# A change to a kernel

A Trainium2 kernel in Tile. Each change is traced through the code before it is run; then its result is given, and at the end why.

## The inputs

From the reference program:

~~~python
D_MODEL = 1024
BATCH = 1
SEQ = 1024
DEPTH = 1
HEAD_DIM = 64
A_Q_HEADS = 8
A_KV_HEADS = 2
A_WIDTH = A_Q_HEADS * HEAD_DIM
A_KV_WIDTH = A_KV_HEADS * HEAD_DIM
WINDOW = 128
BLOCK = 128
B_WIDTH = 256
B_BLOCKS = 4
B_BLOCK_DIM = B_WIDTH // B_BLOCKS
CONV_WIDTH = 4
LRU_C = 8.0
C_HEADS = 4
C_WIDTH = C_HEADS * HEAD_DIM
DECAY_RANK = 32
AICL_RANK = 32
VRES_RANK = 16
C_SHIFT_WIDTH = 3 * C_WIDTH + DECAY_RANK + AICL_RANK
GN_EPS = 64e-5
D_MIX = A_WIDTH + B_WIDTH + C_WIDTH
SPLIT_SIZES = (A_WIDTH, A_KV_WIDTH, A_KV_WIDTH, A_WIDTH,
               B_WIDTH, B_WIDTH,
               C_SHIFT_WIDTH, C_WIDTH)
D_IN = sum(SPLIT_SIZES)
LN_EPS = 1e-5
ALPHA = (2 * DEPTH) ** 0.25
BETA = (8 * DEPTH) ** -0.25
_first_inputs = first_inputs
_narrow_inputs = first_inputs
DEPTH_2 = 2
N_A = DEPTH_2 // 2
N_B = DEPTH_2 - N_A
N_META = 16
POOL_WINDOWS = (2, 4, 8, 16)
N_POOL_GROUPS = len(POOL_WINDOWS)
POOL_GROUP_DIM = D_MODEL // N_POOL_GROUPS
N_HEADS = 8
QK_NOPE_DIM = 128
def setup_inputs(seed=0):
    out = dict(first_inputs(seed))
    for name, value in second_inputs(seed + 1).items():
        if name != "x":
            out[name + "_2"] = value
    return out
def setup_inputs(seed=0):
    import zlib
    import numpy as np
    out = dict(_drawn_inputs(seed))
    spreads = {}
    factors = {'attn_sinks': 3.326,
     'meta_tokens_2': 3.48,
     'a_norm_2': 3.158,
     'a_scale_2': 3.119,
     'b_norm_2': 8.0,
     'b_q_norm_2': 8.0,
     'kv_norm_2': 8.0,
     'kv_lat_norm_2': 8.0,
     'router_g_bias_2': 22.047,
     'router_e_bias_2': 6.861}
    for name, (base, spread) in spreads.items():
        noise = np.random.default_rng([zlib.crc32(name.encode()), seed]).standard_normal(out[name].shape)
        drawn = base * np.exp(spread * noise) if base else spread * noise
        out[name] = __import__('jax').numpy.asarray(drawn.astype(out[name].dtype))
    for name, factor in factors.items():
        out[name] = (out[name] * factor).astype(out[name].dtype)
    return out
~~~

## The kernel

This version passes the check below. Parts that the changes do not touch are left out, as marked.

~~~python
import itertools
import numpy as np
from contextlib import ExitStack
import concourse.bacc as bacc
import concourse.bass as bass
import concourse.tile as tile
from concourse import mybir
from concourse._compat import with_exitstack
from concourse.bass_utils import run_bass_kernel_spmd
F32 = mybir.dt.float32
F32R = mybir.dt.float32r
BF16 = mybir.dt.bfloat16
I32 = mybir.dt.int32
AF = mybir.ActivationFunctionType
ALU = mybir.AluOpType
AX = mybir.AxisListType
PSUM = bass.MemoryType.PSUM
DRAM = bass.MemoryType.DRAM
D = 1024
S = 1024
NMETA = 16
L = S + NMETA
NT = 9
NE = 32
FE = 256
BIG = 1048576.0
EPS = 1e-6
def rows_of(i):
    return NMETA if i == 0 else 128
def tok0(i):
    return 0 if i == 0 else NMETA + 128 * (i - 1)
BASE_CONST = (("upper", 128), ("tok1", 4 * NT), ("valid", 2 * NT), ("iota", 128))
VECTORS = (("rwkv_w0", 2), ("rwkv_a0", 2), ("rwkv_kk", 2), ("rwkv_ka", 2), ("rwkv_gn_w", 2), ("rwkv_gn_b", 2), ("conv_b", 2),
# ... lines 34 to 74 left out
def moe_rows(lay):
    return (L, 0) if lay == 0 else (S, NMETA)
class Ctx:
    pass
def setup(K, ctx, cst):
    nc, tc = K.nc, K.tc
    K.const = ctx.enter_context(tc.tile_pool(name="const", bufs=1))
    K.small = K.moec = K.work = K.wring = None
    K.dram = ctx.enter_context(tc.tile_pool(name="dram", bufs=1, space=DRAM))
    K.ident = K.const.tile([128, 128], F32, name="ident")
    nc.scalar.dma_start(K.ident, cst["ident"])
    vec = K.const.tile([128, sum(n for _, n in VECTORS)], F32, name="vec")
    nc.scalar.dma_start(vec, K.A["vec"])
    K.vec = {}
    o = 0
    for name, n in VECTORS:
        K.vec[name] = vec[:, o:o + n]
        o += n
    K.vec["conv_w"] = K.vec["conv_w"].rearrange("p (q w) -> p q w", q=2)
    base = K.const.tile([128, sum(n for _, n in BASE_CONST)], F32, name="base")
# ... lines 95 to 99 left out
    K.upper_b = K.const.tile([128, 128], BF16, name="upper_b")
    nc.vector.tensor_copy(K.upper_b, K.upper)
    K.ones_b = K.const.tile([128, 128], BF16, name="ones_b")
    nc.vector.memset(K.ones_b, 1.0)
    K.mhalf = K.const.tile([128, 1], F32, name="mhalf")
    nc.vector.memset(K.mhalf, -0.5)
    K.rank8 = K.const.tile([128, 8], F32, name="rank8")
    nc.vector.tensor_scalar(K.rank8, K.iota[:, 0:8], -1.0, 8.0, op0=ALU.mult, op1=ALU.add)
    K.rank4 = K.rank8[:, 4:8]
    K.hn_d = [K.dram.tile([moe_rows(l)[0], D], F32, name=f"hn_d{l}") for l in range(2)]
    K.h_d = [K.dram.tile([S, D], F32, name=f"h_d{l}") for l in range(2)]
    K.y_d = [K.dram.tile([2 * moe_rows(l)[0], D], F32, name=f"y_d{l}") for l in range(2)]
CH = 32
NCH = S // CH
HC = 0.5 * float(np.exp(-0.5))
ALPHA = 2.0 ** 0.25
C_Q, C_K, C_V, C_GA, C_XB, C_GB, C_C, C_GC = 0, 512, 640, 768, 1280, 1536, 1792, 2624
FIRST_CONST = (("bones", 128), ("scanm", 256), ("maskg", 128), ("maskw", 256))
# ... lines 118 to 137 left out
def mm3(nc, out, l, r, start=True, stop=True):
    nc.tensor.matmul(out, lhsT=l[0], rhs=r[0], start=start, stop=False)
    nc.tensor.matmul(out, lhsT=l[0], rhs=r[1], start=False, stop=False)
    nc.tensor.matmul(out, lhsT=l[1], rhs=r[0], start=False, stop=stop)
def split(nc, src, hi, lo, scale=None):
    if scale is None:
        nc.scalar.activation(hi, src, AF.Copy)
    else:
        nc.scalar.activation(hi, src, AF.Copy, scale=scale)
    if scale is None:
        nc.vector.tensor_tensor(lo, src, hi.bitcast(F32), op=ALU.subtract)
    else:
        nc.vector.scalar_tensor_tensor(lo, src, scale, hi.bitcast(F32), op0=ALU.mult, op1=ALU.subtract)
GAPS = 1.0, 1.4, 0.5
URGENT = 0
SPLIT_FIRST = 100
class Weave:
    def __init__(w):
        w.t, w.streams, w.n = 0.0, [], 0
    def add(w, prio, gen, wait=0.0):
        w.n += 1
        w.streams.append([prio, w.n, w.t + wait, gen])
        w.streams.sort(key=lambda x: x[:2])
    def run(w, until):
        while not until():
            late = []
            for s in list(w.streams):
                if s[2] > w.t + 1e-6:
                    late.append(s[2])
                    continue
                try:
# ... lines 169 to 179 left out
class First:
    def __init__(f, K, cst):
        f.K = K
# ... lines 183 to 187 left out
        t = c.tile([128, n], F32, name="cfirst")
# ... lines 189 to 194 left out
        hb = c.tile([128, 6, 2], F32, name="vhb")
# ... lines 196 to 198 left out
        sp = c.tile([128, 2, 2], F32, name="vsp")
# ... lines 200 to 206 left out
        f.e12 = c.tile([128, 1], F32, name="e12")
        nc.vector.memset(f.e12, 1e-12)
        d = K.dram
        f.d_in = d.tile([5, 256, S], F32, name="d_in")
        f.d_op = d.tile([5, 256, S], F32, name="d_op")
        f.d_n = d.tile([4, NCH, 32, 32], F32, name="d_n")
        f.d_z = d.tile([4, NCH, 32, 32], F32, name="d_z")
    def load_x(f):
        nc, K = f.nc, f.K
# ... lines 216 to 218 left out
        for i in range(8):
            x = f.io.tile([128, D], F32, name="x_in", tag="x_in", bufs=4)
            nc.sync.dma_start(x, f.A["x"][0, i * 128:(i + 1) * 128, :])
            for a in range(2):
                tp = f.ps.tile([128, 4, 128], F32, name="tpx", tag=("tpp", "rg")[a])
# ... lines 224 to 230 left out
    def wload(f, cols):
        nc = f.nc
        raw = f.wp.tile([128, 8, 128], F32, name="wraw", tag="wraw", bufs=1)
        m = 0
        for c0, n in cols:
            nc.sync.dma_start(raw[:, :, m:m + n], f.A["w_in"][0][:, c0:c0 + n].rearrange("(j p) c -> p j c", p=128))
            m += n
        hi = f.wp.tile([128, 8, 128], F32R, name="whi", tag="whi", bufs=2)
        lo = f.wp.tile([128, 8, 128], F32R, name="wlo", tag="wlo", bufs=2)
        nc.scalar.activation(hi[:, :, :m], raw[:, :, :m], AF.Copy)
        f.lo_eng.tensor_tensor(lo[:, :, :m], raw[:, :, :m], hi[:, :, :m].bitcast(F32), op=ALU.subtract)
        return hi, lo, m
    def mtiles(f, items):
        nc = f.nc
        nxt = f.wload(items[0][0])
        for k, (cols, make, ready) in enumerate(items):
# ... lines 247 to 252 left out
            for h in range(2):
                while f.have_x < 4 * h + 4 or ready is not None and not ready(h):
                    yield None
                ps = f.ps.tile([128, 512], F32, name="pm", tag="acc", bufs=2)
# ... lines 257 to 264 left out
    def shifted(f, B, mucol, m, then):
        nc, v = f.nc, f.v
        cs = B.tile([128, S + 1], F32, name="cs", tag="cs", bufs=1)
        nc.gpsimd.memset(cs[:, 0:1], 0.0)
        def sink(h, ps):
            nc.scalar.activation(cs[:m, 1 + h * 512:513 + h * 512], ps, AF.Copy)
            if h:
                d = B.tile([128, S], F32, name="csd", tag="csd", bufs=1)
                nc.gpsimd.tensor_tensor(d[:m], cs[:m, 0:S], cs[:m, 1:S + 1], op=ALU.subtract)
                xs = B.tile([128, S], F32, name="xs", tag="xs", bufs=2)
                nc.vector.scalar_tensor_tensor(xs[:m], d[:m], v["mu"][:m, mucol:mucol + 1], cs[:m, 1:S + 1], op0=ALU.mult,
                                               op1=ALU.add)
                then(xs)
        return sink
    def c_items(f, B):
        nc = f.nc
        def low(wl):
            nc.scalar.activation(wl[0:32], wl[0:32], AF.Tanh)
            x3 = [B.tile([96, S], F32R, name=f"x3{i}", bufs=1) for i in range(2)]
            for i, x in enumerate(x3):
                r, o = slice(32 * i, 32 * i + 32), slice(32 - 32 * i, 64 - 32 * i)
                nc.scalar.activation(x[r], wl[r], AF.Copy)
                nc.vector.tensor_tensor(x[o], wl[r], x[r].bitcast(F32), op=ALU.subtract)
                nc.gpsimd.tensor_copy(x[64:96], wl[r])
            f.W.add(1, f.low_rank(B, x3), 12.0)
        items = [([(C_C + 768, 64)], lambda: f.shifted(B, 6, 64, low), None)]
        for n, c0, m0 in ((2, 256, 2), (3, 0, 0), (4, 512, 4)):
            for q in range(2):
                def put(xs, n=n, q=q):
                    nc.scalar.dma_start(f.d_in[n, q * 128:(q + 1) * 128, :], xs)
                items.append(([(C_C + c0 + q * 128, 128)], lambda q=q, m0=m0, put=put: f.shifted(B, m0 + q, 128, put), None))
        return items
    def low_rank(f, B, x3):
        nc, v = f.nc, f.v
        w3 = B.tile([96, 2, 256], F32R, name="w3", bufs=1)
        raw = B.tile([96, 2, 256], F32, name="w2", bufs=1)
# ... lines 301 to 304 left out
        for i in range(2):
            for q in range(2):
                o = B.tile([128, S], F32, name="wo", tag="xs", bufs=2)
                for h in range(2):
                    ps = f.ps.tile([128, 512], F32, name="pw", tag=("sc", "oo")[h])
# ... lines 310 to 319 left out
    def prep(f, P, u):
        nc, K, v = f.nc, f.K, f.v
        ts = slice(u * 256, (u + 1) * 256)
        W = [128, 2, 256]
        T = lambda n, b=1: P.tile(W, F32, name="p_" + n, tag="p_" + n, bufs=b)
        bc = lambda n: v[n][:, :, None].to_broadcast(W)
        dr = lambda d, i, j: d[i:j, :, ts].rearrange("n (q p) t -> p n q t", p=128)
        l3 = P.tile([128, 3, 2, 256], F32, name="l3", tag="l3", bufs=2)
        l2 = P.tile([128, 2, 2, 256], F32, name="l2", tag="l2", bufs=1)
# ... lines 329 to 337 left out
        sq = P.tile(W, F32, name="p_sq", tag="p_w", bufs=3)
        nc.scalar.activation(sq, kk, AF.Square)
        yield 0.0, 6.0
        ps = f.ps.tile([128, 512], F32, name="pk", tag="rs")
# ... lines 342 to 345 left out
        t = P.tile(W, F32, name="p_t", tag="p_w", bufs=3)
# ... lines 347 to 352 left out
        ps = f.ps.tile([128, 512], F32, name="pb", tag="rs")
# ... lines 354 to 360 left out
        e = P.tile(W, F32, name="p_e", tag="p_w", bufs=3)
# ... lines 362 to 365 left out
        e2 = P.tile(W, F32, name="p_e2", tag="p_w", bufs=3)
# ... lines 367 to 370 left out
        e3 = P.tile(W, F32, name="p_e3", tag="p_w", bufs=3)
# ... lines 372 to 377 left out
        pn = f.ps.tile([128, 8, 32], F32, name="pn", tag="rc")
# ... lines 379 to 385 left out
        n1 = P.tile([128, 8, 32], F32, name="n1", tag="n1", bufs=1)
# ... lines 387 to 391 left out
    def solve(f, P):
        nc = f.nc
        n = P.tile([128, 32, 32], F32, name="sv_n", tag="sv_n", bufs=1)
        nc.sync.dma_start(n, f.d_n.rearrange("g c s t -> (g c) s t"))
        x = P.tile([128, 32, 32], F32, name="sv_x", tag="sv_x", bufs=1)
        nc.gpsimd.memset(x, 0.0)
        nc.gpsimd.memset(x.rearrange("p j t -> p (j t)")[:, 0::33], 1.0)
        tmp = P.tile([128, 32, 32], F32, name="sv_t", tag="sv_t", bufs=1)
# ... lines 400 to 405 left out
    def chain_init(f, R):
        nc = f.nc
        f.bk = []
        for b in range(2):
            bk = R.tile([128, 4, 4, 2, 32], F32, name=f"bk{b}", bufs=1)
            ar = R.tile([128, 4, 2, 2, 2, 32], F32, name=f"ar{b}", bufs=1)
            zb = R.tile([128, 4, 4, 32], F32, name=f"zb{b}", bufs=1)
            for t in (bk, ar, zb):
                nc.gpsimd.memset(t, 0.0)
            f.bk.append((bk, ar, zb))
        f.S = R.tile([128, 2, 64], F32, name="S0", tag="S", bufs=3)
        nc.vector.memset(f.S, 0.0)
    def chain_load(f, R, g):
# ... lines 419 to 422 left out
        c2 = R.tile([128, 2, 2, 128], F32, name="c2", tag="c2", bufs=1)
        ars = R.tile([128, 2, 2, 128], F32, name="ars", tag="ars", bufs=2)
        bon = R.tile([128, 2, 128], F32, name="bon", tag="bon", bufs=2)
# ... lines 426 to 429 left out
        cv = R.tile([128, 2, 128], F32, name="cv", tag="cv", bufs=1)
# ... lines 431 to 442 left out
        yall = R.tile([128, 4, 64], F32, name="yall", tag="yall", bufs=2)
        return ars, bon, yall, cv
    def chain(f, R):
        nc, K, v = f.nc, f.K, f.v
# ... lines 447 to 449 left out
        def local_a(i):
# ... lines 451 to 453 left out
            st = f.ps.tile([128, 512], F32, name="rs", tag="rs")
            tps = st[:, 0:256].rearrange("p (q k) -> p q k", q=2)
            if c == 0:
# ... lines 457 to 459 left out
                f.vt4 = R.tile([128, 2, 128], F32, name="vt4", tag="vt4", bufs=2)
# ... lines 461 to 463 left out
            X = R.tile([128, 2, 64], F32, name="X", tag="X", bufs=2)
# ... lines 465 to 468 left out
            bkt = R.tile([128, 2, 128], F32, name="bkt", tag="bkt", bufs=2)
            nc.scalar.activation(bkt, tps, AF.Copy)
            return X, bkt
        def local_b(i):
# ... lines 473 to 475 left out
            st = f.ps.tile([128, 512], F32, name="rg", tag="rg")
# ... lines 477 to 480 left out
            ge = R.tile([128, 2, 2, 2, 32], F32, name="ge", tag="ge", bufs=2)
# ... lines 482 to 489 left out
        for i in range(NCH):
# ... lines 491 to 496 left out
            SP = R.tile([128, 2, 64], F32, name="SP", tag="SP", bufs=2)
            with f.first():
                nc.gpsimd.tensor_tensor(SP, S0, f.pc[:, :, i][:, :, None].to_broadcast([128, 2, 64]), op=ALU.mult)
            e = f.ps.tile([128, 512], F32, name="re", tag="rg")[:, 0:64]
# ... lines 501 to 505 left out
            es = R.tile([128, 64], F32, name="es", tag="es", bufs=2)
# ... lines 507 to 515 left out
            d = f.ps.tile([128, 512], F32, name="rd", tag="rc")[:, 0:64]
# ... lines 517 to 526 left out
            s = f.ps.tile([128, 512], F32, name="rx", tag="rs")[:, 0:128].rearrange("p (q v) -> p q v", q=2)
            for q in range(2):
                nc.tensor.matmul(s[:, q, :], lhsT=bkt[:, q, :], rhs=X[:, q, :], start=True, stop=True)
            f.S = R.tile([128, 2, 64], F32, name="S1", tag="S", bufs=3)
# ... lines 531 to 535 left out
            yp = f.ps.tile([128, 512], F32, name="ry", tag="rc")[:, 0:64]
# ... lines 537 to 546 left out
    def chain_out(f, R, g, L):
        nc, K, v = f.nc, f.K, f.v
        bon, yall = L[1:3]
        ts = slice(g * 128, (g + 1) * 128)
        W = [128, 4, 64]
        mean = R.tile([128, 4, 1], F32, name="gmean", tag="gmean", bufs=2)
# ... lines 553 to 555 left out
        sq = R.tile(W, F32, name="gsq", tag="yo", bufs=1)
        nc.gpsimd.tensor_tensor(sq, yall, yall, op=ALU.mult)
        var = R.tile([128, 4, 1], F32, name="gvar", tag="gvar", bufs=2)
# ... lines 559 to 563 left out
        yt = f.ps.tile([128, 2, 2, 2, 32], F32, name="yt", tag="tpp")
        for a in range(2):
            nc.tensor.transpose(yt[:, a].rearrange("p q h t -> p (q h t)"), yall[:, 2 * a:2 * a + 2].rearrange("p c v -> p (c v)"), K.ident)
        y = R.tile([128, 2, 2, 2, 32], F32, name="yo", tag="yo", bufs=1)
# ... lines 568 to 578 left out
    def gate(f, cols, m):
        nc = f.nc
        def sink(h, ps):
            t = f.wp.tile([128, 512], F32, name="st", tag="st", bufs=1)
            nc.scalar.activation(t, ps, AF.Tanh, scale=0.5)
            b4 = lambda a: a.rearrange("p (b t) -> p b t", b=4)
            nc.vector.scalar_tensor_tensor(f.y[:, 4 * h:4 * h + 4, m, :], b4(t), 1.0, b4(ps), op0=ALU.add, op1=ALU.mult)
            f.gated.add((m, h))
        return cols, lambda: sink, None
    def lru_item(f, P, q):
        nc = f.nc
        def make():
            xb = P.tile([128, S + 3], F32, name="xb", tag="xb", bufs=1)
            nc.gpsimd.memset(xb[:, 0:3], 0.0)
            def sink(h, ps):
                nc.scalar.activation(xb[:, 3 + h * 512:515 + h * 512], ps, AF.Copy)
                if h:
                    f.xb.append(xb)
            return sink
        return [(C_XB + q * 128, 128)], make, lambda h: f.conv == 2 * q
    def lru(f, P):
        nc, K, v = f.nc, f.K, f.v
        stt = nc.vector.scalar_tensor_tensor
        gw = P.tile([128, 2, 2, 128], F32, name="gw", bufs=1)
        nc.scalar.dma_start(gw, f.A["gw"])
        for q in range(2):
# ... lines 605 to 608 left out
            for h in range(2):
                t0 = h * 512
                T = lambda n, b=1: P.tile([128, 512], F32, name="u_" + n, tag="u_" + n, bufs=b)
# ... lines 612 to 619 left out
                for g in range(2):
                    ps = f.ps.tile([128, 512], F32, name="pg", tag=("sc", "oo")[g])
                    nc.tensor.matmul(ps, lhsT=gw[:, g, q, :], rhs=xc, start=True, stop=True)
                    t = T(f"th{g}")
                    nc.scalar.activation(t, ps, AF.Tanh, scale=0.5, bias=v["hb"][:, 2 + g, q:q + 1])
                    th.append(t)
                la, t2 = th[0], T("t2")
                nc.vector.tensor_scalar(la, la, 1.0, v["sp"][:, 1, q:q + 1], op0=ALU.add, op1=ALU.mult)
# ... lines 628 to 641 left out
    def kv_items(f, P):
        nc, K = f.nc, f.K
        f.kh = [P.tile([128, S], F32R, name=f"kh{g}", bufs=1) for g in range(2)]
        f.kl = [P.tile([128, S], F32R, name=f"kl{g}", bufs=1) for g in range(2)]
        f.vt = P.tile([128, 8, 128], F32, name="vtok", bufs=1)
        f.vch = []
        def ksink(h, ps):
            t = slice(h * 512, (h + 1) * 512)
            for g in range(2):
                r = slice(64 * g, 64 * g + 64)
                for o in range(2):
                    w = slice(64 * o, 64 * o + 64)
                    nc.scalar.activation(f.kh[g][w, t], ps[r], AF.Copy)
                    nc.vector.tensor_tensor(f.kl[g][w, t], ps[r], f.kh[g][w, t].bitcast(F32), op=ALU.subtract)
        def vsink(h, ps):
            t = f.wp.tile([128, 512], F32, name="vch", tag="st", bufs=1)
            nc.scalar.activation(t, ps, AF.Copy)
            f.W.add(2, f.v_by_token(h, t), 1.0)
        return [([(C_K, 128)], lambda: ksink, None), ([(C_V, 128)], lambda: vsink, None)]
    def v_by_token(f, h, t):
        nc = f.nc
        tp = f.ps.tile([128, 4, 128], F32, name="tpv", tag="tpp")
        for i in range(4):
            nc.tensor.transpose(tp[:, i, :], t[:, i * 128:(i + 1) * 128], f.K.ident)
        nc.scalar.activation(f.vt[:, 4 * h:4 * h + 4, :], tp, AF.Copy)
        yield 0.43, 0.0
    def q_item(f, m):
        nc = f.nc
        def make():
            def sink(h, ps):
                qT = [f.Q.tile([128, 512], F32R, name=n, tag=n, bufs=3) for n in ("qT0", "qT1")]
                for g in range(2):
                    r, o = slice(64 * g, 64 * g + 64), slice(64 - 64 * g, 128 - 64 * g)
                    nc.scalar.activation(qT[g][r], ps[r], AF.Copy, scale=0.125)
                    nc.vector.scalar_tensor_tensor(qT[g][o], ps[r], 0.125, qT[g][r].bitcast(F32), op0=ALU.mult,
                                                   op1=ALU.subtract)
                f.qT[2 * m + h] = qT
            return sink
        return ([(C_Q + m * 64, 64), (C_Q + 256 + m * 64, 64)], make,
                lambda h: f.scored >= 8 * (m - 1) + 4 * h)
    def swa(f, P):
        nc, K, v = f.nc, f.K, f.v
        W = f.W
        f.scored = 0
        s_of, at = {}, {}
        def scores(b):
# ... lines 688 to 690 left out
            sc = f.ps.tile([128, 2, 256], F32, name="sc", tag="sc")
            s = s_of[b] = P.tile([128, 2, 256], F32, name="s", tag="s", bufs=2)
            sm = P.tile([128, 5, 2], F32, name="sm", tag="sm", bufs=3)
# ... lines 694 to 713 left out
        def turn(b):
            m, n = divmod(b, 8)
            b0 = 1 if n == 0 else 0
            tp = f.ps.tile([128, 2, 2, 128], F32, name="tpp", tag="tpp")
            for g in range(2):
                for c in range(b0, 2):
                    nc.tensor.transpose(tp[:, g, c, :], s_of[b][:, g, c * 128:(c + 1) * 128], K.ident)
            pT = P.tile([128, 2, 2, 128], F32, name="pT", tag="pT", bufs=2)
            nc.scalar.activation(pT[:, :, b0:], tp[:, :, b0:], AF.Copy)
            return pT
        def values(b, pT):
            m, n = divmod(b, 8)
            b0 = 1 if n == 0 else 0
            if n % 2 == 0:
                f.oo = f.ps.tile([128, 2, 128], F32, name="oo", tag="oo")
# ... lines 729 to 754 left out
    def proj(f, tiles):
# ... lines 756 to 760 left out
        for j in range(8):
            tag = ("wraw", "whi", "wlo")[j % 3]
            raw = f.wp.tile([128, D], F32, name="woraw", tag=tag, bufs=1 if j % 3 == 0 else 2)
# ... lines 764 to 770 left out
        for i in range(tiles):
            while f.done <= i or f.ya <= i or not f.lru_done:
                yield None
            yield from f.out_tile(i, [f.wp.tile([128, 8, 128], F32R, name=n, tag=n, bufs=2) for n in ("whi", "wlo")],
                                  lambda: f.ps.tile([128, 512], F32, name="po", tag="acc", bufs=2))
# ... lines 776 to 790 left out
    def out_proj(f, P, started):
        nc, K, A = f.nc, f.K, f.A
        two = lambda: [P.tile([128, 8, 128], F32R, name=n, tag=n, bufs=2) for n in ("yhi", "ylo")]
        ys = two()
        g = P.tile([128, 2, D], F32, name="lng", bufs=1)
        nc.scalar.dma_start(g[:, 0, :], A["ln_g"][0][None, :].to_broadcast([128, D]))
        nc.scalar.dma_start(g[:, 1, :], A["ln_b"][0][None, :].to_broadcast([128, D]))
        for i in range(8):
            if i >= started:
                for n, _ in enumerate(f.out_tile(i, ys or two(), lambda: K.ps_a.tile([128, 512], F32, name="po", tag="acc"))):
# ... lines 801 to 806 left out
            st = P.tile([128, 2, 6], F32, name="bst", tag="bst", bufs=2)
            for c in range(2):
                nc.vector.bn_stats(st[:, c, :], x[:, c * 512:c * 512 + 512])
            mv = P.tile([128, 4], F32, name="mv", tag="mv", bufs=2)
# ... lines 811 to 816 left out
    def run(f, hold, ctx, started):
        nc, tc, K = f.nc, f.tc, f.K
        W = f.W = Weave()
# ... lines 820 to 824 left out
        with ExitStack() as st:
            pool = lambda n, side="left": tc.tile_pool(name=n, bufs=1, side=side, reuse_waits="tile")
            f.ps = st.enter_context(tc.tile_pool(name="ps1", bufs=1, space=PSUM, reuse_waits="tile"))
            f.arena = hold.enter_context(pool("arena")).tile([128, 16384], F32, name="arena", bufs=1)
            f.wp = st.enter_context(pool("wp"))
            f.hp = ctx.enter_context(pool("hp", "right"))
            f.y = f.hp.tile([128, 8, 8, 128], F32, name="yT", tag="hp", bufs=1)
            f.h = [None] + [f.y[:, i].rearrange("p m t -> p (m t)") for i in range(8)]
            f.pc = f.c.tile([128, 2, NCH], F32, name="pc", bufs=1)
# ... lines 834 to 845 left out
                        def prep():
                            for u in range(4):
                                yield from f.prep(P, u)
# ... lines 849 to 868 left out
def first_max(K, v, n, rank, out, tag):
    nc = K.nc
    m = K.small.tile([128, NT, 1], F32, name="fm", tag=tag + "m", bufs=1)
    nc.vector.tensor_reduce(m, v, AX.X, ALU.max)
    eq = K.small.tile([128, NT, n], F32, name="fe", tag=tag + "e", bufs=1)
    nc.vector.tensor_tensor(eq, v, m.to_broadcast([128, NT, n]), op=ALU.is_equal)
    nc.vector.tensor_tensor(eq, eq, rank[:, None, :].to_broadcast([128, NT, n]), op=ALU.mult)
    k = K.small.tile([128, NT, 1], F32, name="fk", tag=tag + "k", bufs=1)
    nc.vector.tensor_reduce(k, eq, AX.X, ALU.max)
    nc.vector.tensor_tensor(out, eq, k.to_broadcast([128, NT, n]), op=ALU.is_equal)
    return m
def moe_consts(K, lay, P):
    nc, A = K.nc, K.A
    wr = P.tile([128, 8, 36], F32, name="wr", bufs=1)
# ... lines 883 to 885 left out
    rb = P.tile([128, 36], F32, name="rb", bufs=1)
    nc.scalar.dma_start(rb[:, 0:4], A["router_g_bias_2"][lay][None, :].to_broadcast([128, 4]))
    nc.scalar.dma_start(rb[:, 4:36], A["router_e_bias_2"][lay][None, :].to_broadcast([128, 32]))
    g = P.tile([128, D], F32, name="fg", bufs=1)
    nc.scalar.dma_start(g, A["ffn_norm_2"][lay][None, :].to_broadcast([128, D]))
    lg = K.moec.tile([128, NT, 36], F32, name="lg", bufs=1)
    nc.vector.memset(lg[:, 0, :], 0.0)
    return wr, rb, g, lg
def moe_front(K, lay, P, i, x, C):
# ... lines 895 to 898 left out
    hT = P.tile([128, 8, 128], F32, name="hT", tag="hT", bufs=2)
    for a in range(2):
        tp = K.ps_f.tile([128, 4, 128], F32, name="tp", tag="f")
# ... lines 902 to 906 left out
    pl = K.ps_f.tile([128, 512], F32, name="pl", tag="f")
# ... lines 908 to 910 left out
    hn = P.tile([128, D], F32, name="hn", tag="hn", bufs=K.hbufs)
# ... lines 912 to 918 left out
def moe_route(K, lay, lg):
    nc = K.nc
    sm, mc = K.small, K.moec
    T = lambda n, sh, p=sm, dt=F32: p.tile([128] + sh, dt, name=n, bufs=1)
# ... lines 923 to 939 left out
    pp = K.ps_a.tile([128, 512], F32, name="pp", tag="acc")
# ... lines 941 to 944 left out
    pc = K.ps_a.tile([128, 512], F32, name="pc", tag="acc")
# ... lines 946 to 962 left out
    R = dict(pos=pos, rhs=rhs, cnt=cnti)
    R["tab"] = slot_table(K, lay, R, pos, K.tabs)
    nc.vector.tensor_reduce(cnt, pc[:, 0:32], AX.X, ALU.max)
    nc.vector.tensor_copy(cnti, cnt)
    e4, s4, d, den = T("e4", [NT, 4]), T("s4", [NT, 1]), T("gd", [NT, 1]), T("gden", [NT, 1])
    gate = R["gate"] = mc.tile([128, NT, 2], F32, name="gate")
# ... lines 969 to 977 left out
def slot_table(K, lay, R, pos, P):
    nc = K.nc
    ps = K.ps_a.tile([128, 512], F32, name="pst", tag="acc")
    for j in (1, 0):
        n = 32 * (2 + j)
        for i0, i1 in ((0, 5), (5, NT)):
            sh = [128, i1 - i0, 128]
            oh = K.small.tile([128, 5, 128], BF16, name="poh", tag="poh", bufs=2)
# ... lines 986 to 990 left out
    row, z = (K.small.tile([128, 32], F32, name=n, tag=n, bufs=1) for n in ("trow", "tz"))
    lo = K.small.tile([128, 32], F32, name="tlo", tag="tlo", bufs=1)
# ... lines 993 to 996 left out
    tab = P.tile([128, 2, 32], I32, name="tab", bufs=1)
    nc.vector.tensor_copy(tab[:, 0], row)
    nc.vector.scalar_tensor_tensor(tab[:, 1], ps[:, 64:96], float(moe_rows(lay)[0]), row, op0=ALU.mult, op1=ALU.add)
    return tab
def load_unit(K, lay, e, k, t):
    nc, A = K.nc, K.A
# ... lines 1003 to 1013 left out
class Weights:
    def __init__(w, K, lay, P, n):
        w.K, w.lay, w.slots, w.units = K, lay, [], []
        w.extend(P, n)
    def extend(w, P, n):
        w.slots = [(P, f"wu{k}") for k in range(n)] + w.slots
    def borrow(w, t, until):
        w.until = until
        w.slots = [(t[:, 2048 * k:2048 * k + 2048], None) for k in range(t.shape[1] // 2048)] + w.slots
    def tile(w):
        s = w.slots.pop(0)
        while s[1] is None and len(w.units) >= w.until:
            s = w.slots.pop(0)
        w.slots.append(s)
        return s[0] if s[1] is None else s[0].tile([128, 2048], F32, name="wu", tag=s[1], bufs=1)
    def feed(w, n=1):
        for _ in range(n):
            u = len(w.units)
            if u < 3 * NE:
                w.units.append(load_unit(w.K, w.lay, u // 3, u % 3, w.tile()))
def halves(K, src):
    r = []
    for n in ("whi", "wlo"):
        t = K.work.tile([128, 1024], F32R, name=n, tag=n, bufs=4)
        r.append(t.rearrange("p (a b c) -> p a b c", a=src.shape[1], b=src.shape[2]))
    split(K.nc, src, r[0], r[1])
    return r
def gather(K, lay, src, xg):
    K.nc.gpsimd.indirect_dma_start(out=xg, out_offset=None, in_=K.hn_d[lay],
                                   in_offset=bass.IndirectOffsetOnAxis(ap=src, axis=0),
                                   bounds_check=moe_rows(lay)[0] - 1, oob_is_err=False)
    return xg
def expert(K, lay, get, done, xg, dst, y_d):
    nc = K.nc
    xT = [K.work.tile([128, 8, 128], F32R, name=n, tag=n, bufs=2) for n in ("xThi", "xTlo")]
    for a in range(2):
        tp = K.ps_t.tile([128, 4, 128], F32, name="tp", tag="tp")
        for j in range(4):
            nc.tensor.transpose(tp[:, j, :], xg[:, (4 * a + j) * 128:(4 * a + j + 1) * 128], K.ident)
        split(nc, tp, xT[0][:, 4 * a:4 * a + 4, :], xT[1][:, 4 * a:4 * a + 4, :])
    pg = K.ps_m.tile([128, 2, FE], F32, name="pg", tag="pg")
    for b in range(4):
        if b % 2 == 0:
            gu = get(b // 2)
        hi, lo = halves(K, gu[:, :, 2 * (b % 2):2 * (b % 2) + 2, :])
        if b % 2:
            done()
        for i in range(2):
            j = 2 * b + i
            mm3(nc, pg, (xT[0][:, j, :], xT[1][:, j, :]), (hi[:, :, i, :], lo[:, :, i, :]), start=j == 0, stop=j == 7)
    sg = K.work.tile([128, FE], F32, name="sg", tag="sg", bufs=1)
    nc.scalar.activation(sg, pg[:, 0, :], AF.Silu)
    hh = K.work.tile([128, FE], F32, name="hh", tag="hh", bufs=2)
    nc.vector.tensor_tensor(hh, sg, pg[:, 1, :], op=ALU.mult)
    th = K.ps_a.tile([128, 4, 128], F32, name="th", tag="acc")
    for j in range(2):
        nc.tensor.transpose(th[:, j, :], hh[:, j * 128:(j + 1) * 128], K.ident)
    hT = [K.work.tile([128, 2, 128], F32R, name=n, tag=n, bufs=2) for n in ("hhhi", "hhlo")]
    split(nc, th[:, 0:2, :], hT[0], hT[1])
    y = K.work.tile([128, D], F32, name="ye", tag="ye", bufs=2)
    py = K.ps_m.tile([128, 2, 512], F32, name="py", tag="py", bufs=1)
    wd = get(2)
    for j in range(2):
        hi, lo = halves(K, wd[:, j:j + 1, :].rearrange("p o (q d) -> p o q d", q=2))
        for q in range(2):
            mm3(nc, py[:, q], (hT[0][:, j, :], hT[1][:, j, :]), (hi[:, 0, q, :], lo[:, 0, q, :]), start=j == 0, stop=j == 1)
    done()
    nc.scalar.activation(y, py.rearrange("p q d -> p (q d)"), AF.Copy)
    st = nc.gpsimd.indirect_dma_start(out=y_d, out_offset=bass.IndirectOffsetOnAxis(ap=dst, axis=0),
                                      in_=y, in_offset=None, bounds_check=2 * moe_rows(lay)[0] - 1, oob_is_err=False)
    for o in K.scat:
        K.tc.declare_no_dep(st.ins, o.ins, reason="other rows")
    K.scat.append(st)
RING = 11
MORE_AT = 29
def moe_experts(K, lay, lg, w):
    nc, tc = K.nc, K.tc
    pool = K.pool
    y_d = K.y_d[lay]
    with pool("mtab") as K.tabs:
        K.xg = []
        for b in range(2):
            t = K.tabs.tile([128, D], F32, name=f"xg{b}", bufs=1)
            nc.gpsimd.memset(t, 0.0)
            K.xg.append(t)
        with pool("mrt") as K.small:
            R = moe_route(K, lay, lg)
            tab = R["tab"]
        with pool("mexp") as K.work, tc.tile_pool(name="ps_m", bufs=2, space=PSUM, reuse_waits="tile") as K.ps_m:
            K.scat = []
            xg = [gather(K, lay, tab[:, 0, e:e + 1], K.xg[e]) for e in range(2)]
            for e in range(NE):
                if e == MORE_AT:
                    moe_more(K, lay, R, y_d, w)
                    K.scat = []
                expert(K, lay, lambda k: w.units[3 * e + k], w.feed, xg[e], tab[:, 1, e:e + 1], y_d)
                if e + 2 < NE:
                    xg.append(gather(K, lay, tab[:, 0, e + 2:e + 3], K.xg[e % 2]))
    return R["gate"]
def moe_add(K, lay, P, h, gate):
    nc = K.nc
    y_d = K.y_d[lay]
    n = moe_rows(lay)
    yv = y_d.rearrange("(j t) d -> t j d", j=2)
    ys = {}
    def load(i):
        r, t0 = rows_of(i), tok0(i) - n[1]
        ys[i] = P.tile([128, 2, D], F32, name="yc", tag="yc", bufs=K.ybufs)
        nc.sync.dma_start(ys[i][:r], yv[t0:t0 + r])
    for i in range(lay, min(NT, lay + K.ybufs)):
        load(i)
    for i in range(lay, NT):
        r = rows_of(i)
        y = ys.pop(i)
        for j in range(2):
            nc.vector.scalar_tensor_tensor(h[i][:r], y[:r, j], gate[:r, i, j:j + 1], h[i][:r], op0=ALU.mult, op1=ALU.add)
        if i + K.ybufs < NT:
            load(i + K.ybufs)
        yield i
def moe_more(K, lay, R, y_d, w):
    nc, tc = K.nc, K.tc
    n = nc.values_load(R["cnt"][0:1, 0:1], min_val=0, max_val=L)
    wo, xg = w.tile(), w.tile()[:, :D]
    with tc.If(n > 128):
        nblk = (n + 127) // 128
        with K.pool("mov") as K.small:
            pos = K.small.tile([128, 2, NT], F32, name="pos2", bufs=1)
            nc.vector.tensor_copy(pos, R["pos"])
            with tc.For_i(1, nblk, 1) as b:
                nc.vector.tensor_scalar(pos, pos, -128.0, None, op0=ALU.add)
                tab = slot_table(K, lay, R, pos, K.small)
                with tc.For_i(0, NE, 1) as e:
                    K.scat = []
                    get = lambda k: load_unit(K, lay, e, k, wo)
                    nc.gpsimd.memset(xg, 0.0)
                    sd = K.small.tile([128, 2], I32, name="sd", bufs=1)
                    nc.vector.tensor_copy(sd[:, 0:1], tab[:, 0, bass.ds(e, 1)])
                    nc.vector.tensor_copy(sd[:, 1:2], tab[:, 1, bass.ds(e, 1)])
                    expert(K, lay, get, lambda: None, gather(K, lay, sd[:, 0:1], xg), sd[:, 1:2], y_d)
WIN = (2, 4, 8, 16)
ASCALE = float((128 + 64) ** -0.5)
# ... lines 1155 to 1189 left out
def rstd(K, P, src, rows, n, tag):
    nc = K.nc
    junk = P.tile([128, n], BF16, name="jk", tag="jk" + tag, bufs=1)
    ss = P.tile([128, 3], F32, name="ss", tag="ss" + tag, bufs=3)
    nc.scalar.activation(junk[:rows], src, AF.Square, accum_out=ss[:rows, 0:1])
    nc.vector.tensor_scalar(ss[:rows, 1:2], ss[:rows, 0:1], 1.0 / n, EPS, op0=ALU.mult, op1=ALU.add)
    nc.gpsimd.tensor_tensor(ss[:rows, 2:3], ss[:rows, 1:2], K.mhalf[:rows], op=ALU.pow)
    return ss[:rows, 2:3]
def bcast_row(K, P, src, name, n=D):
    t = P.tile([128, n], F32, name=name, bufs=1)
    K.nc.scalar.dma_start(t, src[None, :].to_broadcast([128, n]))
    return t
def load_const(K, P, cst, names):
    o = {}
    for n in names:
        t = P.tile(list(cst[n].shape), F32, name="c" + n, bufs=1)
        K.nc.scalar.dma_start(t, cst[n])
        o[n] = t
    return o
def pool_mixer(K, P, cst, h):
    nc, A = K.nc, K.A
    C = load_const(K, P, cst, ("band", "band0"))
    last = None
    hna = lambda n: P.tile([128, D], F32, name=n, tag="hna", bufs=3)
    sc = hna("asc")
    nc.scalar.dma_start(sc, A["a_scale_2"][0][None, :].to_broadcast([128, D]))
    w = [P.tile([128, 4, 2, 256], F32R, name=n, bufs=1) for n in ("awhi", "awlo")]
# ... lines 1217 to 1225 left out
    for i in range(NT):
# ... lines 1227 to 1230 left out
        pp = [P.tile([128, 8, 128], F32R, name=n, tag=n, bufs=2) for n in ("pphi", "pplo")]
        halo = P.tile([128, 8, 16], F32, name="halo", tag="halo", bufs=2)
        band = C["band0"] if i == 0 else C["band"]
        for j0, j1 in ((0, 3), (3, 6), (6, 8)):
            n = j1 - j0
            ps = K.ps_t.tile([128, 3, 144], F32, name="pb", tag="tp")
# ... lines 1237 to 1244 left out
        for a in range(2):
            ps = K.ps_p.tile([128, 512], F32, name="pa", tag="pa")
# ... lines 1247 to 1254 left out
class Mla:
    def __init__(m, K, cst):
        m.K, m.cst = K, cst
        m.nc, m.A = K.nc, K.A
        m.oT_d = K.dram.tile([8, 128, S], F32, name="oT_d")
        m.h_d = K.dram.tile([S, D], F32, name="h_d")
        v = m.v = K.vec
        m.nc.vector.tensor_scalar(v["b_q_norm_2"], v["b_q_norm_2"], ASCALE, None, op0=ALU.mult)
    def outputs(m, P):
        m.ckT = [P.tile([128, 2, L], F32R, name=n, bufs=1) for n in ("ckhi", "cklo")]
        m.cqT = [P.tile([128, 3, S], F32R, name=n, bufs=1) for n in ("cqhi", "cqlo")]
        m.kr1 = P.tile([128, L], F32R, name="kr1", bufs=1)
        m.krl = P.tile([128, L], F32R, name="krl", bufs=1)
    def gained(m, P, src, k, n, gain, name, bufs=1):
        nc = m.nc
        raw = P.tile([128, k, n], F32, name=name + "r", tag=f"raw{k * n}", bufs=bufs)
        src = src if type(src) is list else [src]
        for a, x in enumerate(src):
            nc.sync.dma_start(raw[:, :, a * n // len(src):(a + 1) * n // len(src)], x)
        w = [P.tile([128, k, n], F32R, name=name + x, tag=name + x, bufs=bufs) for x in ("hi", "lo")]
        for j in range(k):
            split(nc, raw[:, j], w[0][:, j], w[1][:, j], scale=gain[:, j:j + 1])
        return w
    def rope_op(m, P, ps, r, i, nh, out, tag):
        nc = m.nc
        c = m.rope[:r, i, 0][:, None, :].to_broadcast([r, nh, 64])
        u = P.tile([128, nh, 64], F32, name="ru", tag="ru" + tag, bufs=1)
        w = P.tile([128, nh, 64], F32, name="rw", tag="rw" + tag, bufs=1)
        nc.vector.tensor_tensor(u[:r], ps, c, op=ALU.mult)
        for a in range(2):
            s = m.rope[:r, i, 1, 32 * a:32 * a + 32][:, None, :].to_broadcast([r, nh, 32])
            nc.vector.tensor_tensor(w[:r, :, 32 * a:32 * a + 32], ps[:, :, 32 - 32 * a:64 - 32 * a], s, op=ALU.mult)
        sh = [r, nh, 2, 64]
        nc.vector.tensor_tensor(out, u[:r][:, :, None, :].to_broadcast(sh), w[:r][:, :, None, :].to_broadcast(sh), op=ALU.add)
    def front_raw(m, ring):
        m.raw = []
        for src, c in ((m.A["w_dkv_2"], 320), (m.A["b_w_dq_2"][0], 384)):
            for a in range(2):
                raw = ring.tile()[:, :4 * c].rearrange("p (j c) -> p j c", j=4)
                m.nc.sync.dma_start(raw, src[a * 512:(a + 1) * 512].rearrange("(j p) c -> p j c", p=128))
                m.raw.append(raw)
    def front_weights(m, P):
        nc, K, A, v = m.nc, m.K, m.A, m.v
        m.wf = []
        for k, c, gain in ((0, 320, v["kv_norm_2"]), (2, 384, v["b_norm_2"])):
            hi, lo = (P.tile([128, 8, c], F32R, name=f"wf{n}{c}", bufs=1) for n in ("hi", "lo"))
            for a in range(2):
                raw = m.raw[k + a]
                for j in range(4 * a, 4 * a + 4):
                    split(nc, raw[:, j - 4 * a], hi[:, j], lo[:, j], scale=gain[:, j:j + 1])
            m.wf.append((hi, lo))
    def front(m, P, h, tiles):
        nc, K, A, v = m.nc, m.K, m.A, m.v
# ... lines 1308 to 1310 left out
        for i in tiles:
# ... lines 1312 to 1318 left out
            hT = [P.tile([128, 8, 128], F32R, name=n, tag=n, bufs=2) for n in ("hThi", "hTlo")]
            for a in range(2):
                tp = K.ps_t.tile([128, 4, 128], F32, name="tph", tag="tp")
# ... lines 1322 to 1324 left out
            c = K.ps_a.tile([128, 512], F32, name="pc", tag="acc")
# ... lines 1326 to 1329 left out
            if i:
                cq = K.ps_f.tile([128, 512], F32, name="pq", tag="q")
                for j in range(8):
                    mm3(nc, cq[:, :384], (hT[0][:, j, :], hT[1][:, j, :]), (wq[0][:, j, :], wq[1][:, j, :]),
                        start=j == 0, stop=j == 7)
            late.append((i, c, cq))
            if len(late) > 1:
                m.latents(P, *late.pop(0))
        m.latents(P, *late.pop(0))
    def latents(m, P, i, c, cq):
        nc, K = m.nc, m.K
# ... lines 1341 to 1343 left out
        cn = P.tile([128, 256], F32, name="cn", tag="cn", bufs=2)
        nc.vector.tensor_scalar(cn[:r], c[:r, :256], rk, None, op0=ALU.mult)
        kr = P.tile([128, 1, 2, 64], F32, name="kr", tag="kr", bufs=2)
        m.rope_op(P, c[:r, 256:320].rearrange("p (h d) -> p h d", h=1), r, i, 1, kr[:r], "k")
        tp = K.ps_f.tile([128, 4, 128], F32, name="tpc", tag="t")
# ... lines 1349 to 1357 left out
        qn = P.tile([128, 384], F32, name="qn", tag="qn", bufs=2)
        nc.vector.tensor_scalar(qn, cq[:, :384], rq, None, op0=ALU.mult)
        tp = K.ps_f.tile([128, 4, 128], F32, name="tpq", tag="t")
# ... lines 1361 to 1364 left out
    def k_proj(m, P, hd):
        nc, K = m.nc, m.K
        w = m.gained(P, m.A["w_uk_2"].rearrange("(j p) h d -> p j h d", p=128)[:, :, hd, :], 2, 128, m.v["kv_lat_norm_2"], "uk")
        kn = [P.tile([128, L], F32R, name=n, tag=n, bufs=2) for n in ("knhi", "knlo")]
        for k0, k1 in ((0, 348), (348, 694), (694, 1040)):
            ps = K.ps_a.tile([128, 512], F32, name="pkn", tag="acc")
            for j in range(2):
                mm3(nc, ps[:, :k1 - k0], (w[0][:, j], w[1][:, j]), (m.ckT[0][:, j, k0:k1], m.ckT[1][:, j, k0:k1]),
                    start=j == 0, stop=j == 1)
            split(nc, ps[:, :k1 - k0], kn[0][:, k0:k1], kn[1][:, k0:k1])
        return kn
    def q_weights(m, P, heads, cols, tag):
        src = m.A["b_w_uq_2"][0].rearrange("(j p) h d -> p j h d", p=128)
        return m.gained(P, [src[:, :, hd, cols] for hd in heads], 3, 128, m.v["b_q_norm_2"], tag)
    def q_proj(m, P, w):
        nc, K = m.nc, m.K
        qn = [P.tile([128, S], F32R, name=n, tag=n, bufs=2) for n in ("qnhi", "qnlo")]
        for a in range(2):
            ts = slice(a * 512, (a + 1) * 512)
            ps = K.ps_a.tile([128, 512], F32, name="pqn", tag="acc")
            for j in range(3):
                mm3(nc, ps, (w[0][:, j, 0:128], w[1][:, j, 0:128]), (m.cqT[0][:, j, ts], m.cqT[1][:, j, ts]),
                    start=j == 0, stop=j == 2)
            split(nc, ps, qn[0][:, ts], qn[1][:, ts])
        return qn
    def r_proj(m, P, w, half, qr=None):
        nc, K = m.nc, m.K
        qr = qr or [P.tile([128, S], F32R, name="qr", tag="qr", bufs=3) for _ in range(2)]
        for a in half:
            ts = slice(a * 512, (a + 1) * 512)
            ps = K.ps_a.tile([128, 512], F32, name="pqr", tag="acc")
            for j in range(3):
                mm3(nc, ps, (w[0][:, j], w[1][:, j]), (m.cqT[0][:, j, ts], m.cqT[1][:, j, ts]), start=j == 0, stop=j == 2)
            t = [P.tile([128, 512], F32, name="rt", tag=f"rt{b}", bufs=1) for b in range(2)]
# ... lines 1399 to 1408 left out
    def v_proj(m, P, pr, tiles, part=None):
        nc, K = m.nc, m.K
        if part is None:
# ... lines 1412 to 1414 left out
            part = [P.tile([128, NT, 256], F32R, name=n, tag=n, bufs=2) for n in ("vhi", "vlo")], w
        vt, w = part
        for i in tiles:
            r = rows_of(i)
            ts = slice(tok0(i), tok0(i) + r)
            ps = K.ps_a.tile([128, 512], F32, name="pv", tag="acc")
# ... lines 1421 to 1425 left out
    def attention(m, P):
        nc, K, A, v = m.nc, m.K, m.A, m.v
        mk = P.tile([128, 128], BF16, name="mkb", bufs=1)
        nc.gpsimd.dma_start(mk, m.cst["maskc"])
        idb = P.tile([128, 128], BF16, name="idb", bufs=1)
        nc.vector.tensor_copy(idb, K.ident)
        m.ropeq = P.tile([128, 2, S], F32, name="ropeq", bufs=1)
# ... lines 1433 to 1440 left out
        for hd in range(8):
            for p in range(4):
                pT = [P.tile([128, NT, 256], F32R, name=n, tag=n, bufs=2) for n in ("pThi", "pTlo")]
# ... lines 1444 to 1465 left out
    def values(m, P, hd, p, vt, pT):
        nc, K = m.nc, m.K
        po = K.ps_a.tile([128, 512], F32, name="po", tag="acc")
# ... lines 1469 to 1476 left out
        o = P.tile([128, 256], F32, name="oT", tag="oT", bufs=3)
        nc.scalar.activation(o, po[:, :256], AF.Copy)
        nc.sync.dma_start(m.oT_d[hd, :, p * 256:(p + 1) * 256], o)
    def softmax(m, P, i, qn, qr, kn, mk, idb, pT, q0):
        nc, K = m.nc, m.K
# ... lines 1482 to 1489 left out
        sc = K.ps_s.tile([128, 2, 512], F32, name="sc", tag="sc")
        parts = [sc[:, a, :w] for a, w in enumerate(ch[:2])]
        if i == 8:
            sx = K.ps_a.tile([128, 512], F32, name="sx", tag="acc")
            parts.append(sx[:, :ch[2]])
        k0 = 0
        for a, w in enumerate(ch):
# ... lines 1497 to 1504 left out
        s = P.tile([128, 8], F32, name="ms", tag="ms", bufs=3)
        pw = P.tile([128, L], F32, name="pw", tag="pw", bufs=2)
# ... lines 1507 to 1519 left out
        for j0 in range(0, i + 1, 4):
            j1 = min(j0 + 4, i + 1)
            tp = K.ps_t.tile([128, 4, 128], F32, name="tpP", tag="tp")
# ... lines 1523 to 1525 left out
    def out_proj(m, P, h, then, ring):
        nc, K, A = m.nc, m.K, m.A
        w = [[P.tile([128, D], F32R, name=f"wo{n}{j}", bufs=1) for n in ("hi", "lo")] for j in range(8)]
        for b in range(4):
            raw = ring.tile().rearrange("p (j d) -> p j d", j=2)
# ... lines 1531 to 1534 left out
        for b in range(4):
            y = ring.tile().rearrange("p (j t) -> p j t", j=8)
# ... lines 1537 to 1541 left out
        for i in range(8):
            y = [P.tile([128, 8, 128], F32R, name=n, tag=n, bufs=2) for n in ("oyhi", "oylo")]
# ... lines 1544 to 1547 left out
            for c in range(2):
                cs = slice(c * 512, c * 512 + 512)
                ps = K.ps_a.tile([128, 512], F32, name="po2", tag="acc")
# ... lines 1551 to 1554 left out
def final_norm(K, P, h, out, tiles):
    nc = K.nc
    g = bcast_row(K, P, K.A["final_norm_2"], "fin")
    for i in tiles:
        rs = rstd(K, P, h[i], 128, D, "n")
        o = P.tile([128, D], F32, name="fo", tag="fo", bufs=3)
        nc.vector.scalar_tensor_tensor(o, h[i], rs, g, op0=ALU.mult, op1=ALU.mult)
        nc.sync.dma_start(out[0, (i - 1) * 128:i * 128, :], o)
def reload(K, lay, P, h):
    t = P.tile([128, 8, D], F32, name="hh", tag="hp", bufs=1)
    for i in range(8):
        K.nc.sync.dma_start(t[:, i], K.h_d[lay][i * 128:(i + 1) * 128, :])
    return h[:1] + [t[:, i] for i in range(8)]
LAG = 3
STARTED = 2
FEED = 1
def second(K, m, cst, f, hold, hctx, out):
    tc, nc = K.tc, K.nc
    pool = K.pool = lambda n, side="left": tc.tile_pool(name=n, bufs=1, side=side, reuse_waits="tile")
    psum = lambda n, b: tc.tile_pool(name=n, bufs=b, space=PSUM, reuse_waits="tile")
    h = f.h
    h[0] = hctx.enter_context(pool("h0", "right")).tile([128, D], F32, name="h0", bufs=1)
    nc.sync.dma_start(h[0][:16], K.A["meta_tokens_2"])
    K.hbufs = 2
    K.ps_a = K.pctx.enter_context(psum("ps_a", 2))
    K.ps_t = K.pctx.enter_context(psum("ps_t", 2))
    octx, rctx = ExitStack(), ExitStack()
    K.ybufs = 2
    with pool("mc0", "right") as K.moec:
        with pool("pm", "right") as P, psum("ps_f", 2) as K.ps_f, psum("ps_p", 2) as K.ps_p:
            C = moe_consts(K, 0, P)
# ... lines 1586 to 1589 left out
                def step(i, fill):
                    for _ in range(2):
                        for s in (fill, mix if i < NT else None, fronts[i - 1] if i else None):
                            if s is not None:
                                next(s)
# ... lines 1595 to 1600 left out
            hold.close()
            w = Weights(K, 0, rctx.enter_context(pool("wr0")), RING)
            for i in range(8 - LAG, NT + 1):
                w.feed(FEED)
                step(i, None)
            w.feed(RING - FEED * (LAG + 2))
            w.borrow(f.hp.tile([128, 8192], F32, name="hw", tag="hp", bufs=1), 3 * NE - RING)
            w.feed(4)
# ... lines 1609 to 1611 left out
        with pool("fw", "right") as P:
            m.front_weights(P)
            rctx.close()
            O = octx.enter_context(pool("mo"))
# ... lines 1616 to 1622 left out
    with pool("hp2", "right") as H, pool("mc1", "right") as K.moec:
        t = H.tile([128, 8, D], F32, name="hh", tag="hp", bufs=1)
        h = [None] + [t[:, i] for i in range(8)]
        with pool("wr1") as R:
            w = Weights(K, 1, R, 9)
            K.hbufs = 1
            with pool("mfr", "right") as F, psum("ps_f", 3) as K.ps_f:
                C = moe_consts(K, 1, F)
                with pool("mw") as P:
                    m.out_proj(P, h, lambda i: [None for _ in moe_front(K, 1, F, i, h[i], C)], w)
            with pool("wx") as R:
                w.extend(R, RING - 9)
                w.feed(RING - 9)
                w.borrow(H.tile([128, 8192], F32, name="hw", tag="hp", bufs=1), 3 * NE - RING)
                w.feed(4)
                gate = moe_experts(K, 1, C[3], w)
        h = reload(K, 1, H, h)
        K.ybufs = 8
# ... lines 1641 to 1643 left out
def tile_model(ctx, tc, A, cst, out):
    K = Ctx()
    K.nc, K.tc, K.A = tc.nc, tc, A
# ... lines 1647 to 1649 left out
    K.pctx = ctx
    hold = ExitStack()
    K.c1 = hold.enter_context(tc.tile_pool(name="c1", bufs=1))
# ... lines 1653 to 1656 left out
_INS = ["x", "w_in", "w_out", "ln_g", "ln_b", "meta_tokens_2", "a_w_2", "a_scale_2", "b_w_dq_2", "b_w_uq_2",
        "b_w_o_2", "w_dkv_2", "w_uk_2", "w_uv_2", "ffn_norm_2", "router_g_2", "router_g_bias_2", "router_e_2",
        "router_e_bias_2", "w_gate_2", "w_up_2", "w_down_2", "final_norm_2"]
def kernel(**inputs):
# ... lines 1661 to 1664 left out
    for name, a in given.items():
        arrays[f"in_{name}"] = a
        A[name] = nc.dram_tensor(f"in_{name}", a.shape, mybir.dt.from_np(a.dtype), kind="ExternalInput").ap()
# ... lines 1668 to 1670 left out
    for name, a in cst.items():
        arrays[f"c_{name}"] = a
        C[name] = nc.dram_tensor(f"c_{name}", a.shape, F32, kind="ExternalInput").ap()
    out = nc.dram_tensor("out", (1, S, D), F32, kind="ExternalOutput").ap()
# ... lines 1675 to 1679 left out
~~~

## The check

Each version is built for the chip and then run in the instruction-level simulator with its race detector on. The run must end, and the outputs must be finite and agree with the reference within bounds. A version can fail by a data race, a semaphore race, a deadlock, NaN or inf, wrong values, a read of memory that it has not written, or a refusal by the build. The simulator fills memory that was never written with NaN and refuses most reads of bytes that still belong to an earlier tile. Tile gives a tile its slot at its first write; tiles of one tag take their slots in the order in which the code first writes them, while other ready work may be reordered; a deadlock over slots is found when the kernel is built. The race detector takes semaphore waits and drains, with what follows from them, as order. Queue order serves between TensorE's matmuls and transposes, except in the row-tile case below; on another engine it does not order a compute instruction's write after an earlier compute instruction's read, whatever the distance. It also counts as data races, when nothing orders them, two engines on one PSUM bank and 32-partition quadrant, reads included; two matmuls from different row tiles of one tiling mode into one bank and quadrant; and two Pool instructions in which different Q7 cores both read or both write the same 16 partitions, the cores being counted from each operand's start partition. A wait on an engine's compute instruction covers its earlier compute instructions. Most reads of SBUF or PSUM bytes last written under another tensor's name are refused, padding included.

## Change 1, to the kernel above

~~~diff
--- before.py
+++ after.py
@@ -1084,7 +1084,7 @@
     for o in K.scat:
         K.tc.declare_no_dep(st.ins, o.ins, reason="other rows")
     K.scat.append(st)
-RING = 11
+RING = 10
 MORE_AT = 29
 def moe_experts(K, lay, lg, w):
     nc, tc = K.nc, K.tc
@@ -1092,7 +1092,7 @@
     y_d = K.y_d[lay]
     with pool("mtab") as K.tabs:
         K.xg = []
-        for b in range(2):
+        for b in range(4):
             t = K.tabs.tile([128, D], F32, name=f"xg{b}", bufs=1)
             nc.gpsimd.memset(t, 0.0)
             K.xg.append(t)
@@ -1101,14 +1101,14 @@
             tab = R["tab"]
         with pool("mexp") as K.work, tc.tile_pool(name="ps_m", bufs=2, space=PSUM, reuse_waits="tile") as K.ps_m:
             K.scat = []
-            xg = [gather(K, lay, tab[:, 0, e:e + 1], K.xg[e]) for e in range(2)]
+            xg = [gather(K, lay, tab[:, 0, e:e + 1], K.xg[e]) for e in range(4)]
             for e in range(NE):
                 if e == MORE_AT:
                     moe_more(K, lay, R, y_d, w)
                     K.scat = []
                 expert(K, lay, lambda k: w.units[3 * e + k], w.feed, xg[e], tab[:, 1, e:e + 1], y_d)
-                if e + 2 < NE:
-                    xg.append(gather(K, lay, tab[:, 0, e + 2:e + 3], K.xg[e % 2]))
+                if e + 4 < NE:
+                    xg.append(gather(K, lay, tab[:, 0, e + 4:e + 5], K.xg[e % 4]))
     return R["gate"]
 def moe_add(K, lay, P, h, gate):
     nc = K.nc
~~~

### Trace

1. The hunks, in order.
   - `RING = 11` becomes 10. It sets the `wu{k}` slot count in pool `wr0`, the `wx` extension (`RING - 9`), the feed counts, and the limit `3 * NE - RING` given to `borrow`.
   - `range(2)` becomes `range(4)`: tiles `xg0`..`xg3` in `mtab`, each `[128, D]` F32.
   - Initial gathers go from 2 to 4.
   - The later gather goes from e+2 into `K.xg[e % 2]` to e+4 into `K.xg[e % 4]`.

2. Space. Two more `[128, 1024]` F32 tiles add 2 × 4096 = 8192 bytes per partition. One `wu` slot of `[128, 2048]` F32 returns 8192 bytes, from `wr0` in layer 0 and from `wx` in layer 1. The net change is zero in both.

3. Gather indices. Does expert e read its own rows? The list starts with entries 0..3. After expert 0, entry 4 goes to `K.xg[0]`; after expert 13, entry 17 goes to `K.xg[1]`, last read by expert 13; after expert 27, entry 31 goes to `K.xg[3]`. At e=28, `e + 4 < NE` is false. `xg[e]` always names tile e % 4, and its previous reader precedes the gather in the code, so Tile draws that order. All four tiles are memset before any gather, so rows skipped by the bounds check hold finite data. The largest column, `tab[:, 0, 31:32]`, is within 32. This part is consistent.

4. Weight ring, layer 0, filling. `range(8 - LAG, NT + 1)` is 5..9, so 5 feeds; `RING - FEED * (LAG + 2)` = 5 more. Units 0..9 sit in wu0..wu9. `borrow` prepends 8192/2048 = 4 slots with `until` = 96 − 10 = 86, and `feed(4)` puts units 10..13 there. In total 14 units are ahead. Lines 1609 to 1611 are left out; nothing is assumed from them beyond the call to the experts.

5. Rotation. Each `expert` calls `done()` three times (b=1, b=3, the end), so finishing unit u feeds unit u+14. Unit 14 returns to wu0, unit 24 to the first borrowed slot. Units 70..79 use the ring and 80..83 the borrowed slots; units 84..93 use wu0..wu9. For unit 94, `len(w.units) >= w.until` holds (94 ≥ 86), so the four borrowed slots are dropped and unit 94 gets wu0 and unit 95 gets wu1. Is early reuse a fault, since unit 94 is fed after unit 80 while unit 84 is unread? Each ring load takes a new tile, so its write can wait for unit 84's release; the later experts 27 and 28 provide those reads without needing unit 94. No cycle arises there.

6. Who takes a slot after unit 95? `moe_more` does, at `MORE_AT = 29`: `wo, xg = w.tile(), w.tile()[:, :D]`. By then experts 0..28 have finished units 0..86 in code order. The next slots are wu2 and wu3. wu2 holds unit 86, finished by expert 28. wu3 holds unit 87, which expert 29 reads through `w.units[3 * e + k]` with e=29, k=0.

7. The old count for comparison: 15 slots, `until` 85. Units 75..85 are in wu0..wu10, and 86..95 in wu0..wu9. The two tiles taken at expert 29 are then wu10 (unit 85) and wu0 (unit 86), both finished. So the old constants fit `MORE_AT` exactly, and the new ones are short by one unit.

8. Can the new `xg` wait for unit 87 harmlessly? Its first write is `nc.gpsimd.memset(xg, 0.0)`, inside `tc.If(n > 128)` and two `For_i` loops. The `If` is traced whatever the count is. That write needs wu3, with `bufs=1`, released by unit 87's tile, whose readers are the `halves` splits of expert 29, written after `moe_more`. Could those splits move ahead of the block? They write `K.work` tiles `whi` and `wlo`. The expert call inside the block writes the same tags first in code order, and tiles of one tag are first written in that order. The block is also scheduled as one unit, so expert 29 cannot run between its parts. Therefore expert 29 waits for the block, and the block waits for expert 29's read of unit 87.

9. Layer 1 calls the same routine; parts of its ring use are left out, and layer 0 is met first.

10. Forecast: the gathers and space hold, but the slot cycle on wu3 is fixed by the printed counts and independent of data. It should surface as a deadlock over slots while the kernel is built, before any value is computed.

Verdict before the run: it deadlocks (chance of passing: 4 in 100).

### Result

The version deadlocked.

~~~text
DeadlockException: Deadlock detected!
Tile wu_10225 (needed by I-10226, InstDMACopy from kernel.py::1294) is waiting for a slot of tag 'wu4' of pool 'wr0' (bufs=1); all of that tag's slots are held by wu_9307.
Tile wu_10227 (needed by I-10228, InstDMACopy from kernel.py::1294) is waiting for a slot of tag 'wu5' of pool 'wr0' (bufs=1); all of that tag's slots are held by wu_9348.
Tile wu_10229 (needed by I-10230, InstDMACopy from kernel.py::1294) is waiting for a slot of tag 'wu6' of pool 'wr0' (bufs=1); all of that tag's slots are held by wu_9370.
Tile wu_10231 (needed by I-10232, InstDMACopy from kernel.py::1294) is waiting for a slot of tag 'wu7' of pool 'wr0' (bufs=1); all of that tag's slots are held by wu_9412.
Tile wu_9735 (needed by I-9736, BassTileConditionalBlock from kernel.py::1137) is waiting for a slot of tag 'wu3' of pool 'wr0' (bufs=1); all of that tag's slots are held by wu_9265.
If the tiles on a line above must be live at the same time, raise bufs= for their tag or give some of them another tag.
  line 1675, in kernel: with tile.TileContext(nc) as tc:
~~~

## Trying a fix

Step 8 found this: `wu_9735` is the inner `xg` of `moe_more`, and `wu_9265` on `wu3` is unit 87. The `wu4` to `wu7` lines, `front_raw` loads, follow from it. The block must come after expert 29, so `MORE_AT` has to be 30, for both layers.

~~~diff
--- before.py
+++ after.py
@@ -1086,5 +1086,5 @@
     K.scat.append(st)
 RING = 10
-MORE_AT = 29
+MORE_AT = 30
 def moe_experts(K, lay, lg, w):
     nc, tc = K.nc, K.tc
~~~

Before the block, experts 0..29 now finish units 0..89, so `wu2` and `wu3`, holding 86 and 87, are free. Experts 30 and 31 read units 90..95 from `wu6` to `wu9`, `wu0` and `wu1`, which the block does not take. Space is unchanged, and all gathers precede the block. Layer 1 likely rotates alike, though its feeds in `out_proj` are left out; a race hidden by the deadlock remains the other risk. Chance of passing: 88 in 100.

The patched version passed the check.

The run confirms that with `MORE_AT = 30` the build finds no slot cycle and the outputs pass; the patched version was not run on a chip. The patch cures the fault for the check. It leaves two experts after the block, not three. "`MORE_AT` has to be 30" is too strict: by the printed counts, 31 also puts expert 29 first. "Layer 1 likely rotates alike" guessed at left-out feeds.

## Why change 1 failed

The deciding rule is a stated build rule: tiles of one tag are first written in code order. The expert call inside the block therefore writes the `whi` and `wlo` tiles before expert 29 can reach its weights. Before the change, the two slots drawn at `MORE_AT = 29` were wu10 and wu0, with units 85 and 86, both finished by expert 28.

On a chip. The build stops while the instructions are being ordered, so no program exists and nothing reaches a chip.

The trace in hindsight. The forecast was right, by the right cause: steps 6 and 8 decided it. One detail in step 5 is false: "the later experts 27 and 28 provide those reads". Units 84 and 85, in wu0 and wu1, are both read by expert 28 (84, 85, 86); expert 27 reads 81, 82, 83. The finding is unaffected. The recounts in step 4, step 6 and step 7 hold. Step 9 took layer 0 as met first, and the message's pool 'wr0' agrees with that. The traced gather changes in step 3 stand unchanged in the patched version.

To carry over. When a change alters the length of a slot ring that later code also draws from, recount which unit each drawn slot holds at that point, and check that its last reader need not wait for the first write of the newly drawn tile. A reader that comes before the draw in code order is safe where it does not share an `If`, loop or block with that write and nothing makes it wait for that write. A reader after it is safe too where it does not share an `If`, loop or block with that write and nothing makes it wait for that write: unit 94's load takes wu0 ahead of unit 84's reads in code order and only waits for them. Here the reads of unit 87 wait for the block through the tags `whi` and `wlo`.
